# A change to a kernel

A Trainium2 kernel in raw Bass. Each change is traced through the code before it is run; then its result is given, and at the end why.

## The inputs

From the reference program:

~~~python
D_MODEL = 1024
BATCH = 1
SEQ = 256
DEPTH = 2
DN_HEAD_DIM = 128
DN_HEADS = D_MODEL // (2 * DN_HEAD_DIM)
DN_WIDTH = DN_HEADS * DN_HEAD_DIM
DN_CONV = 5
DN_CHUNK = 64
HG_EXPAND = 128
HG_HEAD_DIM = 128
HG_HEADS = D_MODEL // (2 * HG_HEAD_DIM)
HG_KEY_WIDTH = HG_HEADS * HG_EXPAND
HG_VAL_WIDTH = HG_HEADS * HG_HEAD_DIM
HG_CHUNK = 32
D_FF = 2816
FFN_CONV = 3
EPS = 1e-6
IN_SIZES = (3 * DN_WIDTH, DN_WIDTH, 2 * DN_HEADS, 2 * DN_HEADS,
            HG_KEY_WIDTH, HG_KEY_WIDTH, HG_KEY_WIDTH, HG_VAL_WIDTH, HG_VAL_WIDTH,
            D_MODEL, D_MODEL)
IN_COLS = 4 * DN_WIDTH + 4 * DN_HEADS + 3 * HG_KEY_WIDTH + 2 * HG_VAL_WIDTH + 2 * D_MODEL
HEAD_DIM = 64
N_HEADS = D_MODEL // HEAD_DIM
A_KV_HEADS = 4
CMP_BLOCK = 32
CMP_STRIDE = 16
CMP_HIDDEN = 256
SEL_BLOCK = 64
N_SELECT = 16
WINDOW_A = 512
QUERY_BLOCK = 128
B_KV_HEADS = 2
WINDOW_B = 128
N_A_LAYERS = max(1, DEPTH // 2)
CONV_WIDTH = 3
ROPE_THETA = 10000.0
NEG = -1e30
FORCE = 1e6
def setup_inputs(seed=0):
    out = dict(first_inputs(seed))
    for name, value in second_inputs(seed + 1).items():
        if name != "x":
            out[name + "_2"] = value
    return out
def setup_inputs(seed=0):
    import zlib
    import numpy as np
    out = dict(_drawn_inputs(seed))
    spreads = {}
    factors = {'dn_norm': 4.406,
     'hg_norm': 4.816,
     'ffn_conv_bias': 3.147,
     'norm_attn_2': 6.011,
     'norm_ffn_2': 2.77,
     'kv_norm_2': 8.0,
     'b_sinks_2': 9.368,
     'ffn_conv_b_2': 2.82,
     'final_norm_2': 8.061}
    for name, (base, spread) in spreads.items():
        noise = np.random.default_rng([zlib.crc32(name.encode()), seed]).standard_normal(out[name].shape)
        drawn = base * np.exp(spread * noise) if base else spread * noise
        out[name] = jnp.asarray(drawn.astype(out[name].dtype))
    for name, factor in factors.items():
        out[name] = (out[name] * factor).astype(out[name].dtype)
    return out
~~~

## The kernel

This version passes the check below. Parts that the changes do not touch are left out, as marked.

~~~python
import numpy as np
from contextlib import ExitStack
import concourse.bass as bass
from concourse import mybir
F = mybir.dt.float32
R = mybir.dt.float32r
U8 = mybir.dt.uint8
ALU = mybir.AluOpType
ACT = mybir.ActivationFunctionType
AX = mybir.AxisListType.X
NEG = -1e30
EPS = 1e-6
NRAW = 3
NWS = 3
DFF_T = 22
def par_layout():
    at, n = {}, 0
    for name, w in [("mix_norm", 16), ("ffn_norm", 16), ("final_norm", 8), ("norm_attn_2", 16),
                    ("norm_ffn_2", 16), ("kv_norm_2", 8), ("final_norm_2", 8), ("dn_conv", 120),
                    ("dn_norm", 2), ("hg_norm", 2), ("lb", 16), ("ffn_conv", 132), ("ffn_conv_bias", 44),
                    ("ffn_conv_w_2", 264), ("ffn_conv_b_2", 88), ("a_log", 16), ("dt_bias", 16),
                    ("sinks", 16), ("pe_k", 16), ("pe_v", 16)]:
        at[name] = n
        n += w
    return at, n
CN = {n: i * 128 for i, n in enumerate(
    ["ident", "TU", "TL", "MF", "MZ", "MB", "MP", "ROT"])}
CN_COS, CN_SIN = 8 * 128, 8 * 128 + 256
CN_CC, CN_CS = 8 * 128 + 512, 8 * 128 + 527
CN_CM, CN_CV = 8 * 128 + 542, 8 * 128 + 542 + 32
CN_W = CN_CV + 32
class Sem:
    def __init__(self, handle):
        self.h, self.n = handle, 0
class Queue:
    def __init__(self, sem):
        self.s, self.items = Sem(sem), []
    def put(self, fn, *deps, inc=True):
        if inc:
            self.s.n += 1
        self.items.append((deps, fn, (self.s.h, 1) if inc else None))
        return (self.s, self.s.n)
    def dma(self, fn, sem, *deps):
        sem.n += 16
        self.items.append((deps, fn, (sem.h, 16)))
        return (sem, sem.n)
    def now(self):
        return (self.s, self.s.n)
    def emit(self, eng):
        seen = {}
        def wait(d):
            if d is None:
                return
            if isinstance(d, list):
                for x in d:
                    wait(x)
                return
            s, v = d
            if v > seen.get(id(s), 0):
                seen[id(s)] = v
                eng.wait_ge(s.h, v)
# ... lines 62 to 67 left out
def program(nc, a, stop=None, tap=None):
    P_AT, P_W = par_layout()
    ctx = ExitStack()
    with ctx:
        def sb(name, w, dt=F):
            return ctx.enter_context(nc.sbuf_tensor(name, [128, w], dt))
        def new_sem(name):
            return ctx.enter_context(nc.semaphore(name))
        WH, WL = sb("WH", NWS * 2048, R), sb("WL", NWS * 2048, R)
        RAW = sb("RAW", NRAW * 2048)
        XH, XL = sb("XH", 2048, R), sb("XL", 2048, R)
        X = sb("X", 2048)
        C = sb("C", CN_W)
        PR = sb("PR", P_W)
        MK = sb("MK", 21 * 128, U8)
        M16 = sb("M16", 3 * 128, mybir.dt.bfloat16)
        id16, mb16, mp16 = (M16[:, 128 * j:128 * j + 128] for j in range(3))
        SM = sb("SM", 512)
        ONES = sb("ONES", 128)
        SB = sb("SB", 13312)
        with nc.sbuf_tensor("SA", [128, 11280], F) as SA:
            pass
        INH, INL = sb("INH", 22 * 256, R), sb("INL", 22 * 256, R)
        PS = [ctx.enter_context(nc.psum_tensor(f"PS{i}", [128, 512], F)) for i in range(8)]
        V, A, G, T, D = (Queue(new_sem(n)) for n in ("s_v", "s_a", "s_g", "s_t", "s_d"))
# ... lines 93 to 99 left out
        def par(name, i=0, n=1):
            return PR[:, P_AT[name] + i:P_AT[name] + i + n]
        def cn(name, w=128):
            return C[:, CN[name]:CN[name] + w]
        ident, ones = cn("ident"), ONES[:, :]
        def v3(x, n):
            return x.rearrange("p (a b) -> p a b", a=n)
        def fence():
            return [V.now(), A.now(), G.now(), T.now()]
        def tt(out, x, y, op, *deps, q=V):
            return q.put(lambda e: e.tensor_tensor(out, x, y, op), *deps)
        def ts(out, x, s1, s2, op0, op1=None, *deps, q=V):
            if op1 is None:
                return q.put(lambda e: e.tensor_scalar(out, x, s1, None, op0), *deps)
            return q.put(lambda e: e.tensor_scalar(out, x, s1, s2, op0, op1), *deps)
        def stt(out, x, s, y, op0, op1, *deps):
            return V.put(lambda e: e.scalar_tensor_tensor(out=out, in0=x, scalar=s, in1=y, op0=op0, op1=op1), *deps)
        def cp(out, x, *deps, q=V):
            if q is A:
                return A.put(lambda e: e.copy(out, x), *deps)
            return q.put(lambda e: e.tensor_copy(out, x), *deps)
        def act(out, x, f, *deps, bias=0.0, scale=1.0, acc=None):
            if acc is not None:
                return A.put(lambda e: e.activation(out, x, f, bias=bias, scale=scale, accum_out=acc), *deps)
            return A.put(lambda e: e.activation(out, x, f, bias=bias, scale=scale), *deps)
        def tables(name):
            A.put(lambda e: e.preload_act_table_set(name), inc=False)
        def mm(out, l, r, start, stop, *deps, inc=False):
            return T.put(lambda e: e.matmul(out, l, r, start=start, stop=stop, skip_group_check=True), *deps, inc=inc)
        def tr(out, x, *deps, inc=False, k=128):
            return T.put(lambda e: e.transpose(out, x, ident[0:k, 0:k]), *deps, inc=inc)
        free = [(i, None) for i in range(8)]
        def bank():
            i, deps = free.pop(0)
            return i, PS[i], deps
        def give(i, *deps):
            free.append((i, list(deps)))
        plan = []
        def mix_plan(l):
            w = a[f"w_in{l}"]
            order = [0, 1, 2, 3, 4, 5, "ab", 8, 9, 10, 11, 12, 13, 14, 15, 6, 7, 16, 17] + list(range(18, 26))
            for c in order:
                plan.append((a[f"w_ab{l}"] if c == "ab" else w[c], 128 if c == "ab" else 2048))
            for j in range(2):
                plan.append((a[f"w_bdn{l}"][j], 2048))
                plan.append((a[f"w_bhg{l}"][j], 2048))
            for c in range(4):
                plan.append((a[f"w_out{l}"][c], 2048))
        def ffn_plan(up, down):
            for c in range(11):
                plan.append((up[c], 2048))
                plan.append((up[11 + c], 2048))
            for c in range(11):
                plan.append((down[c], 2048))
# ... lines 154 to 157 left out
        for c in [4, 5, 6, 7, "w0", 8, "w1", 9, "w2", 10, "w3", 0, 1, 2, 3]:
            if c in ("w0", "w1", "w2", "w3"):
                as_is.add(len(plan))
                plan.append((a["cmp_w1"][int(c[1])], 2048))
            else:
# ... lines 163 to 175 left out
        def load_to(c):
            while st["load"] <= min(c, len(plan) - 1):
                i = st["load"]
                if i >= NRAW and i - NRAW not in read_at:
                    return
                src, w = plan[i]
                s = i % NRAW
                loaded[i] = D.dma(lambda e, o=RAW[:, s * 2048:s * 2048 + w], r=src: e.dma_start(o, r),
                                  s_raw[s], read_at.get(i - NRAW))
                st["load"] += 1
        def split_to(c):
            while st["split"] <= min(c, len(plan) - 1):
                i = st["split"]
                st["split"] += 1
# ... lines 190 to 202 left out
                def low(i=i, lo=lo, raw=raw, h=h, t1=t1, war=war):
                    t2 = V.put(lambda e: e.tensor_tensor(lo, raw, h.bitcast(F), ALU.subtract), t1, loaded[i], war)
                    halves[i] = [t1, t2]
                    read_at[i] = [t1, t2]
                    load_to(i + NRAW)
# ... lines 208 to 211 left out
        def chunk(ahead=NWS - 1):
            i = st["use"]
            st["use"] += 1
            split_to(i + ahead)
            s = (pair_of[i] % NWS) * 2048
            return i, WH[:, s:s + plan[i][1]], WL[:, s:s + plan[i][1]], halves[i]
        def chunk_as_is():
            i = st["use"]
            st["use"] += 1
            split_to(i + NWS - 1)
            s = (i % NRAW) * 2048
            return i, RAW[:, s:s + plan[i][1]], loaded[i]
        def done(i, tok):
            if i in as_is:
                read_at[i] = [tok]
                load_to(st["split"] - 1 + NRAW)
            else:
                pe_read[i] = [tok]
        def split_act(src, hi, lo, *deps):
            t1 = A.put(lambda e: e.copy(hi, src), *deps)
            return [t1, V.put(lambda e: e.tensor_tensor(lo, src, hi.bitcast(F), ALU.subtract), t1, *deps)]
        def tri(out, pairs, deps, inc_last, kdeps=None):
            n = len(pairs)
            tok = None
            for k, (lh, ll, rh, rl) in enumerate(pairs):
                mm(out, lh, rh, k == 0, False, *deps, kdeps[k] if kdeps else None)
                deps = []
                mm(out, lh, rl, False, False)
                last = k == n - 1
                tok = mm(out, ll, rh, False, last, inc=last and inc_last)
            return tok
        def feat(nk, xh, xl, xdeps, width=256, xo=0):
            i, wh, wl, wd = chunk()
            out = []
            n = width // 128
            for g in range(0, n, 2):
                b, ps, bd = bank()
                for k in range(nk):
                    x = slice((xo + k) * 256, (xo + k) * 256 + 256)
                    for j in range(2):
                        s = slice(k * width + (g + j) * 128, k * width + (g + j) * 128 + 128)
                        o = ps[:, j * 256:j * 256 + 256]
                        mm(o, wh[:, s], xh[:, x], k == 0 and j == 0, False, wd, bd, xdeps[xo + k])
                        mm(o, wh[:, s], xl[:, x], False, False)
                        tok = mm(o, wl[:, s], xh[:, x], False, k == nk - 1, inc=k == nk - 1 and j == 1)
                out.append((b, ps, tok))
            done(i, tok)
            return out
        def tokm(nk, xh, xl, xdeps, width=256):
            i, wh, wl, wd = chunk()
            b, ps, bd = bank()
            for j in range(2):
                pairs = []
                for k in range(nk):
                    s = slice(k * width, k * width + width)
                    x = slice(k * 256 + j * 128, k * 256 + j * 128 + 128)
                    pairs.append((xh[:, x], xl[:, x], wh[:, s], wl[:, s]))
                tok = tri(ps[:, j * 256:j * 256 + width], pairs, [wd, bd], j == 1, xdeps)
            done(i, tok)
            return b, ps, tok
        def narrow(nk, xh, xl, xdeps, width, buf, *war):
            i, wh, wl, wd = chunk()
            b, ps, bd = bank()
            pairs = []
            for k in range(nk):
                s, x = slice(k * width, k * width + width), slice(k * 256, k * 256 + 256)
                pairs.append((wh[:, s], wl[:, s], xh[:, x], xl[:, x]))
            tok = tri(ps[0:width, 0:256], pairs, [wd, bd], True, xdeps)
            done(i, tok)
            t = cp(buf, ps[0:width, 0:256], tok, *war, q=A)
            give(b, t)
            return t
        def turned(width, buf, dep):
            b, ps, bd = bank()
            for j in range(2):
                tok = tr(ps[:, j * width:j * width + width], buf[:, j * 128:j * 128 + 128], dep, bd, inc=j == 1, k=width)
            return b, v3(ps[:, 0:2 * width], 2), tok
        MKF = SB[:, 4096:6784]
        tc = [D.dma(lambda e, o=X[:, 512 * n:512 * n + 512], r=a["xt"][:, 512 * n:512 * n + 512]: e.dma_start(o, r), s_x[n])
              for n in range(4)]
        t_par = D.dma(lambda e: e.dma_start(PR[:, :], a["par"]), s_par)
        load_to(0)
        t_cn = D.dma(lambda e: e.dma_start(C[:, :], a["cn"]), s_c)
        load_to(1)
        t_mkf = D.dma(lambda e: e.dma_start(MKF, a["mk"]), s_mk)
        eps = SM[:, 0:1]
        LB = SM[:, 8:24]
        OML = SM[:, 24:40]
        t_eps = V.put(lambda e: e.memset(eps, EPS))
        t_one = V.put(lambda e: e.memset(ones, 1.0))
        for q in (V, A):
            q.items.append(([t_par], lambda e: None, None))
        tables("natural_log_exp_and_others")
        def masks():
            for q in (V, A, T):
                q.items.append(([t_cn], lambda e: None, None))
            t = V.put(lambda e: e.tensor_copy(MK[:, :], MKF), t_mkf)
            for j, n in enumerate(("ident", "MB", "MP")):
                t = V.put(lambda e, j=j, n=n: e.tensor_copy(M16[:, 128 * j:128 * j + 128], cn(n)))
            return t
        rs = SM[:, 256:512]
        SQ = [SB[:, 512 * n:512 * n + 512] for n in range(4)]
        nrm = {}
        def sq_start():
            nrm["bank"] = bank()
            nrm["free"] = fence()
            nrm["n"] = 0
            nrm["pend"] = []
        def sq_add(xs, dep):
            n = nrm["n"]
            t = act(SQ[n], X[:, xs], ACT.Square, dep, nrm["free"])
            nrm["pend"].append((n, t))
            nrm["n"] += 1
        def sq_flush():
            b, ps, bd = nrm["bank"]
            for n, t in nrm["pend"]:
                sq = SQ[n]
                mm(ps[:, 0:256], ones, sq[:, 0:256], n == 0, False, t, bd)
                nrm["tok"] = mm(ps[:, 0:256], ones, sq[:, 256:512], False, n == 3, inc=n == 3)
            nrm["pend"] = []
        def rms():
            sq_flush()
            b, ps, bd = nrm["bank"]
            t = act(rs, ps[:, 0:256], ACT.Ln, nrm["tok"], t_eps, V.now(), bias=eps, scale=1.0 / 1024)
            give(b, t)
            return act(rs, rs, ACT.Exp, t, scale=-0.5)
        def normed(wname, wi, t_rs, xdeps, war, war_hn=None):
            hn = SB[:, 2048:4096]
            sl = [slice(k * 256, k * 256 + 256) for k in range(8)]
            th, tl = [], []
            def low(k):
                tl.append(V.put(lambda e: e.tensor_tensor(XL[:, sl[k]], hn[:, sl[k]], XH[:, sl[k]].bitcast(F),
                                                          ALU.subtract), th[k], war))
            for k in range(8):
                t1 = stt(hn[:, sl[k]], X[:, sl[k]], par(wname, wi * 8 + k), rs, ALU.mult, ALU.mult, t_rs, xdeps, war_hn or war)
                th.append(A.put(lambda e, k=k: e.copy(XH[:, sl[k]], hn[:, sl[k]]), t1, war))
                if k:
                    low(k - 1)
                if k == 3 and st["use"] == 0:
                    split_to(1)
            low(7)
            return [[x, y] for x, y in zip(th, tl)]
        def norm(wname, wi, xdeps):
            war = [T.now(), V.now(), A.now()]
            t = rms()
            return normed(wname, wi, t, xdeps, war)
        def add_x(outs, f0, half=False):
            toks = []
            for n, (b, ps, tok) in enumerate(outs):
                s = slice((f0 + 2 * n) * 256, (f0 + 2 * n) * 256 + 512)
                if half:
                    t = stt(X[:, s], ps[:, :], 0.5, X[:, s], ALU.mult, ALU.add, tok)
                else:
                    t = tt(X[:, s], X[:, s], ps[:, :], ALU.add, tok)
                give(b, t)
                toks.append(t)
                sq_add(s, t)
            return toks
        def project(xdeps, half=False):
            tx = []
            sq_start()
            for c in range(4):
                r = feat(8, XH, XL, xdeps)
                sq_flush()
                tx += add_x(r, 2 * c, half)
            return tx
        q_, k_, vt = SA[:, 0:1024], SA[:, 1024:2048], SA[:, 2048:3072]
        it, hq = SA[:, 3072:4096], SA[:, 4096:5120]
        bb = SA[:, 5120:5120 + 8 * 258].rearrange("p (c t) -> p c t", c=8)
        kk_ = SA[:, 7184:9232]
        vf = SA[:, 9232:10256]
        ZR = [SA[:, 9232:10256], SA[:, 10256:11280], SA[:, 0:1024]]
        ATd, ATc, QKT = SB[:, 0:2048], SB[:, 2048:3072], SB[:, 3072:6144]
        XI, XT = SB[:, 6144:8192], SB[:, 8192:10240]
        YBs = [SB[:, 10240:10752], SB[:, 10752:11264], SA[:, 1024:1536], SA[:, 1536:2048]]
        att = SB[:, 11264:13312]
        def lower_bounds():
            lb = PR[:, P_AT["lb"]:P_AT["lb"] + 16]
            w = SM[:, 136:200]
            m, e, s = w[:, 0:8], w[:, 8:24], w[:, 24:32]
            t = tt(m, lb[:, 0:8], lb[:, 8:16], ALU.max)
            for j in range(2):
                tj = tt(e[:, 8 * j:8 * j + 8], lb[:, 8 * j:8 * j + 8], m, ALU.subtract, t)
            t = act(e, e, ACT.Exp, tj)
            t = tt(s, e[:, 0:8], e[:, 8:16], ALU.add, t)
            t = V.put(lambda e_: e_.reciprocal(s, s), t)
            for j in range(2):
                tj = tt(e[:, 8 * j:8 * j + 8], e[:, 8 * j:8 * j + 8], s, ALU.mult, t)
            t = tt(w[:, 32:40], e[:, 0:8], e[:, 8:16], ALU.add, tj)
            tt(LB[:, 0:8], e[:, 0:8], e[:, 0:8], ALU.subtract, t)
            t = tt(LB[:, 8:16], w[:, 32:40], e[:, 0:8], ALU.subtract, t)
            t = ts(LB, LB, 0.0, 1.0, ALU.max, ALU.min, t)
            return ts(OML, LB, -1.0, 1.0, ALU.mult, ALU.add, t)
        lbs = []
        def mixer(l, xdeps):
# ... lines 407 to 412 left out
            def finish():
                c, cv, dst, tl = late.pop(0)
                t_qkv.append(act(dst, cv, ACT.Silu, tl, f0))
                if c < 4:
                    sx = slice(c * 512, c * 512 + 512)
                    ssq.append(act(XT[:, sx], qk[:, sx], ACT.Square, t_qkv[c], f0))
            def norms(ns):
                for n in ns:
                    b, ps, bd = bank()
                    nb.append((b, ps, mm(ps[:, :], ones, XT[:, n * 512:n * 512 + 512], True, True, ssq[n], bd, inc=True)))
            for c in range(6):
                (b, ps, tok), = feat(8, XH, XL, xh)
# ... lines 425 to 431 left out
                for sh in (0, 1, 3, 4):
                    o = sh - 2
                    lo, hi = max(0, -o), min(256, 256 - o)
                    for h in range(2):
                        w = par("dn_conv", l * 60 + sh * 12 + 2 * c + h)
                        out = cv[:, h * 256 + lo:h * 256 + hi]
                        tl[h] = stt(out, ps[:, h * 256 + lo + o:h * 256 + hi + o], w, out, ALU.mult, ALU.add, tl[h])
                give(b, tl[0], tl[1])
                if c:
# ... lines 441 to 468 left out
            nea = sg[:, 96:104]
            t1 = act(w1, pv[:, :, 0:8], ACT.Exp, tok, f0, scale=-1.0)
            t1 = ts(w1, w1, 1.0, None, ALU.add, None, t1)
            t1 = V.put(lambda e: e.reciprocal(beta, w1), t1)
            t_beta = ts(nbeta, beta, -1.0, None, ALU.mult, None, t1)
            dtb = par("dt_bias", l * 8, 8).unsqueeze(1).to_broadcast([128, 2, 8])
            t2 = tt(w2, pv[:, :, 8:16], dtb, ALU.add, tok, f0)
            give(b, t1, t2)
            t1 = ts(w1, w2, -1.0, None, ALU.mult, None, t2, t_beta)
            t1 = tt(w1, w1, w2, ALU.min, t1)
            t1 = act(w1, w1, ACT.Exp, t1)
            t1 = act(w1, w1, ACT.Ln, t1, bias=1.0)
            t1 = stt(w2, w2, 0.0, w1, ALU.max, ALU.add, t1)
            t3 = act(nea, par("a_log", l * 8, 8), ACT.Exp, f0)
            t3 = ts(nea, nea, -1.0, None, ALU.mult, None, t3)
# ... lines 484 to 487 left out
            mm(gcp[:, 0, 0:4], cn("TU"), g[:, 0, 0:4], True, True, t_g, bd)
            mm(gcp[:, 1, 0:4], ones, g[:, 0, 0:4], True, False)
            mm(gcp[:, 1, 0:4], cn("TU"), g[:, 1, 0:4], False, True)
            mm(gcp[:, 1, 4:8], cn("TL"), g[:, 1, 4:8], True, True)
            mm(gcp[:, 0, 4:8], ones, g[:, 1, 4:8], True, False)
            tok = mm(gcp[:, 0, 4:8], cn("TL"), g[:, 0, 4:8], False, True, inc=True)
            t_gc = cp(gc, gcp, tok)
# ... lines 495 to 500 left out
            for n in (0, 2, 1, 3):
                b, ps, tok = nb[n]
                sx = slice(n * 512, n * 512 + 512)
                t = act(rq[:, sx], ps[:, :], ACT.Ln, tok, t_eps, f0, bias=eps)
                give(b, t)
                tr1[n] = act(rq[:, sx], rq[:, sx], ACT.Exp, t, scale=-0.5)
            t_k = []
            zb = V.put(lambda e: e.memset(bb[:, :, 0:1], 0.0), f0)
            HT = [[SB[:, 6144 + 512 * (3 * n + m):6656 + 512 * (3 * n + m)] for m in range(3)] for n in range(1)]
            HT.append([SB[:, 7680:8192], SB[:, 10240:10752], SB[:, 10752:11264]])
            def forget(c, r):
# ... lines 512 to 516 left out
                def logs():
                    te = act(E_, E_, ACT.Exp, t)
                    t1 = act(L1, E_, ACT.Ln, te, war, bias=1.0)
                    for j in range(2):
                        i = 2 * c + j
                        s1 = slice(j * 256, j * 256 + 256)
                        t2 = act(L2[:, s1], E_[:, s1], ACT.Ln, te, war, t_lb, bias=1.0, scale=LB[:, l * 8 + i:l * 8 + i + 1])
                    return t1, t2
                def rest(t1, t2):
                    t3 = tt(L2, L2, L1, ALU.subtract, t2, t1)
                    tr_ = act(L1, L1, ACT.Exp, t3, scale=-1.0)
                    for j in range(2):
                        i = 2 * c + j
                        s1 = slice(j * 256, j * 256 + 256)
                        V.put(lambda e, i=i, s1=s1: e.tensor_tensor_scan(
                            bb[:, i, 1:257], onesrow, L2[:, s1], 0.0, ALU.mult, ALU.add), t3, f0, zb)
                    for j in range(2):
                        i = 2 * c + j
                        s1 = slice(j * 256, j * 256 + 256)
                        t_k.append(stt(kk_[:, i * 256:i * 256 + 256], E_[:, s1], OML[:, l * 8 + i:l * 8 + i + 1],
                                       L1[:, s1], ALU.mult, ALU.mult, tr_, f0))
                return logs, rest
            logs, rest = forget(0, r0)
            lg = logs()
            tq, tk = [], []
            def unit(n):
                sx, sk = slice(n * 512, n * 512 + 512), slice(1024 + n * 512, 1536 + n * 512)
                tq.append(stt(q_[:, sx], q_[:, sx], 128.0 ** -0.5, rq[:, sx], ALU.mult, ALU.mult, tr1[n]))
                tk.append(tt(k_[:, sx], k_[:, sx], rq[:, sk], ALU.mult, tr1[n + 2]))
            unit(0)
            rest(*lg)
            unit(1)
            t_vt = []
            for j in range(2):
                b, ps, bd = bank()
                for h in range(4):
                    tok = tr(ps[:, h * 128:h * 128 + 128], vf[:, h * 256 + j * 128:h * 256 + j * 128 + 128], t_qkv[4:], bd, inc=h == 3)
                t = cp(vt[:, j * 512:j * 512 + 512], ps[:, :], tok, f0, q=A)
                give(b, t)
                t_vt.append(t)
            t_vf = tok
            Dm = [att[:, 384 * n:384 * n + 384] for n in range(4)]
            dfree = [[tq, tk]] * 4
            ATdv = ATd.rearrange("p (d j h n) -> p d j h n", d=2, j=2, h=4)
            ATcv = ATc.rearrange("p (d h n) -> p d h n", d=2, h=4)
            QKv = QKT.rearrange("p (d h n) -> p d h n", d=2, h=4)
            f1 = [V.now(), A.now()]
            def dn_setup(h, between):
                bg, pg, bgd = bank()
                bq, pq, bqd = bank()
                for s in range(2):
                    ks = k_[:, h * 256 + s * 128:h * 256 + s * 128 + 128]
                    mm(pg[:, s * 256:s * 256 + 256], ks, k_[:, h * 256:h * 256 + 256], True, True, tk[h // 2], bgd)
                    tgq = mm(pq[:, s * 256:s * 256 + 256], ks, q_[:, h * 256:h * 256 + 256], True, True, tq[h // 2], bqd, inc=s == 1)
                rows = []
                for d in range(2):
                    c = 4 * d + h
                    b, ps, bd = bank()
                    x, o, tri_, lo, hi = (0, 1, "TU", slice(0, 128), slice(128, 256)) if d == 0 else \
                        (1, 0, "TL", slice(128, 256), slice(0, 128))
                    mm(ps[:, lo], gB[:, x, c], cn(tri_), True, True, t_gB, bd)
                    mm(ps[:, hi], gB[:, x, c], ones, True, False)
                    rows.append((b, ps, mm(ps[:, hi], gB[:, o, c], cn(tri_), False, True, inc=True)))
                tes = []
# ... lines 581 to 593 left out
                for d in range(2):
# ... lines 595 to 607 left out
                    dfree[c % 2 + 2 * d] = [t4]
                give(bg, V.now())
                give(bq, V.now())
                return lg
            t_it = []
            def it_chunk(c):
                b, ps, tok = tokm(8, XH, XL, xh)
                t = cp(v3(it, 2)[:, :, c * 256:c * 256 + 256], v3(ps[:, :], 2), tok, f0, q=A)
                give(b, t)
                t_it.append(t)
            rn = r1
            for h in range(4):
                logs, rest = forget(h + 1, rn) if h < 3 else (None, None)
                def between():
                    st["hold"] = True
                    r = feat(8, XH, XL, xh) if h < 2 else it_chunk(h - 2)
                    st["hold"] = False
                    return r, logs() if logs else None
# ... lines 626 to 629 left out
                if rest:
                    rest(*lg)
            t_bb = V.now()
            t_at = V.now()
            MKv = MK[:, :].rearrange("p (k l n) -> p k l n", k=3, l=7)
            XIv, XTv = (x.rearrange("p (g h n) -> p g h n", g=4, h=4) for x in (XI, XT))
# ... lines 636 to 643 left out
            def mask(kind, lv):
                return MKv[:, kind, lv].unsqueeze(1).to_broadcast([128, 4, 128])
            def cpred(out, m, data, *deps):
                return V.put(lambda e: e.copy_predicated(out, m, data), *deps)
            def place(out, ps, kind, lv, tok, *deps):
                if lv < 5 or (kind == 2 and lv == 5):
                    return cpred(out, mask(kind, lv), ps, tok, *deps)
                B = 2 << lv
                hf = B // 2
                for b0 in range(0, 128, B):
                    lo, hi = slice(b0, b0 + hf), slice(b0 + hf, b0 + B)
                    for rows, cols in ([(hi, lo)] if kind == 0 else [(lo, hi)] if kind == 1 else [(lo, hi), (hi, lo)]):
                        t = cp(out[rows, :, cols], ps[rows, :, cols], tok, *deps, q=A)
                return t
            def dn_first(g4):
                d = g4 // 2
                b, ps, bd = bank()
                for h in range(4):
                    tok = tr(ps[:, h * 128:h * 128 + 128], ATg[:, g4, h], t_at, bd, inc=h == 3)
                t2 = cpred(XTv[:, g4], mask(1 - d, 0), ATg[:, g4], t_at, t_x[g4])
                t1 = cpred(XIv[:, g4], mask(d, 0), v3(ps[:, :], 4), tok, t_x[g4])
                give(b, t1)
                t_x[g4] = [t1, t2]
            ylast = [None] * 4
            def dn_y(g4, lv):
                b, ps, bd = bank()
                for h in range(4):
                    tok = mm(ps[:, h * 128:h * 128 + 128], ATg[:, g4, h], XIv[:, g4, h], True, True, t_x[g4], bd, inc=h == 3)
                ty = cp(YBv[g4], v3(ps[:, :], 4), tok, ylast[g4], f2, q=A)
                give(b, ty)
                return ty
# ... lines 675 to 693 left out
            def cut(x, B):
                return x.rearrange("p (h n b) -> p h n b", h=4, b=B)
            def hg_exp(n):
                if n >= len(items):
                    return
                kind, lv = items[n]
                z = ZR[n % 3]
                B = 2 << lv
# ... lines 702 to 711 left out
            def hg_mul(n):
                if n >= len(items):
                    return
                kind, lv = items[n]
# ... lines 716 to 719 left out
                B = 2 << lv
# ... lines 721 to 724 left out
            def hg_mm(n):
                if n >= len(items) or items[n][0] == 0:
                    return
                lv = items[n][1]
# ... lines 729 to 743 left out
            def hg_step(n):
                hg_mm(n)
                hg_exp(n + 2)
                hg_mul(n + 1)
# ... lines 748 to 788 left out
            W = ATd.rearrange("p (d j h n) -> p d j h n", d=2, j=2, h=4)
            TM = [YBv[0], YBv[1]]
# ... lines 791 to 795 left out
            def zproj(c):
                (b, ps, tok), = feat(8, XH, XL, xh)
                t = cp(zg[:, c * 512:c * 512 + 512], ps[:, :], tok, f3, q=A)
                give(b, t)
                t_z.append(t)
            def o_hg(p):
                b, ps, bd = bank()
                for hh in range(2):
                    h = 2 * p + hh
                    o = ps[:, hh * 256:hh * 256 + 256]
                    for s in range(2):
                        tok = mm(o, itv[:, s, h], attv[:, h, s], s == 0, s == 1, t_att, cross, t_it, bd, inc=hh == 1 and s == 1)
                t = cp(O[:, 1024 + p * 512:1536 + p * 512], ps[:, :], tok, f3, q=A)
                give(b, t)
                t_o.append(t)
            def w_solve(d, j, rhs, dep):
                b, ps, bd = bank()
                for h in range(4):
                    tok = mm(ps[:, h * 128:h * 128 + 128], XTv[:, 2 * d + j, h], rhs[:, h], True, True, dep, t_x[2 * d + j], bd, inc=h == 3)
                tw[d, j] = cp(W[:, d, j], v3(ps[:, :], 4), tok, f3, q=A)
                give(b, tw[d, j])
# ... lines 817 to 820 left out
            for d in range(2):
                b, ps, bd = bank()
                for h in range(4):
                    tok = mm(ps[:, h * 128:h * 128 + 128], ATcv[:, d, h], W[:, d, d, h], True, True, tw[d, d], bd, inc=h == 3)
                t = tt(TM[d], v3(ps[:, :], 4), vtv[:, 1 - d], ALU.add, tok, f3)
                give(b, t)
                t_m.append(t)
# ... lines 828 to 847 left out
            sqo = att
            t_sq = [act(sqo[:, s], O[:, s], ACT.Square, t_o, T.now()) for s in (slice(1024, 2048), slice(0, 1024))]
            zproj(2)
            t_r = [None] * 4
            for c in (2, 3, 0, 1):
                s = slice(c * 512, c * 512 + 512)
                b, ps, bd = bank()
                tok = mm(ps[:, :], ones, sqo[:, s], True, True, t_sq[0 if c > 1 else 1], bd, inc=True)
                t = act(rr[:, s], ps[:, :], ACT.Ln, tok, t_eps, f3, tw[1, 0], tw[0, 1], bias=eps, scale=1.0 / 128)
                give(b, t)
                t_r[c] = act(rr[:, s], rr[:, s], ACT.Exp, t, scale=-0.5)
            zproj(3)
            tables("silu_and_others")
# ... lines 861 to 864 left out
            for c in range(8):
                (b, ps, tok), = feat(8, XH, XL, xh)
                if c < 4:
# ... lines 868 to 872 left out
                    t_y += split_act(O[:, s], INH[:, s], INL[:, s], t, t_or, f3)
                t = act(gt[c // 4][:, (c % 4) * 512:(c % 4) * 512 + 512], ps[:, :], ACT.Tanh, tok, t_or, scale=0.5)
                give(b, t)
                t_gt.append(t)
            xfree = [T.now()]
            tmp = [SB[:, 4096:4608], SB[:, 4608:5120]]
            tmpf = [t_or, t_or]
            t_mg = []
            for c in range(2):
                r1 = feat(4, INH, INL, [t_y] * 8, width=512)
                tas = []
                for n in range(2):
                    s = slice((4 * c + 2 * n) * 256, (4 * c + 2 * n) * 256 + 512)
                    b1, p1, k1 = r1[n]
                    tas.append(stt(gt[0][:, s], gt[0][:, s], 1.0, p1[:, :], ALU.add, ALU.mult, t_gt, k1))
                    give(b1, tas[n])
                r2 = feat(4, INH, INL, [t_y] * 8, width=512, xo=4)
                hs = []
                for n in range(2):
                    s = slice((4 * c + 2 * n) * 256, (4 * c + 2 * n) * 256 + 512)
                    b2, p2, k2 = r2[n]
                    tb = stt(gt[1][:, s], gt[1][:, s], 1.0, p2[:, :], ALU.add, ALU.mult, t_gt, k2)
                    give(b2, tb)
                    td = tt(tmp[n], gt[0][:, s], gt[1][:, s], ALU.add, tas[n], tb, tmpf[n])
                    hs.append((td, A.put(lambda e, s=s, n=n: e.copy(XH[:, s], tmp[n]), td, xfree)))
                for n in range(2):
# ... lines 899 to 906 left out
        def down(t_in):
            banks = [bank() for _ in range(4)]
            sq_start()
            for c in range(11):
# ... lines 911 to 913 left out
                for kk, f in order:
                    k = 2 * c + kk
                    xs = slice(k * 256, k * 256 + 256)
                    ws = slice(kk * 1024 + f * 128, kk * 1024 + f * 128 + 128)
                    _, ps, bd = banks[f // 2][:3]
                    o = ps[:, (f % 2) * 256:(f % 2) * 256 + 256]
                    first = k == 0 and f % 2 == 0
                    mm(o, wh[:, ws], INH[:, xs], first, False, wd, bd if k == 0 else None, t_in[k])
                    mm(o, wh[:, ws], INL[:, xs], False, False)
                    last = k == 21
                    tok = mm(o, wl[:, ws], INH[:, xs], False, last, inc=(f == 7 and kk == 1) or (last and f % 2 == 1))
                    if last and f % 2 == 1:
                        banks[f // 2] = banks[f // 2] + (tok,)
                done(i, tok)
            return add_x([(b, ps, tok) for b, ps, _, tok in banks], 0)
        def conv_bank(out, ps, offs, ws, biases, deps, war):
            for h in range(2):
                t = act(out[:, h * 256:h * 256 + 256], ps[:, h * 256:h * 256 + 256], ACT.Identity, deps, war,
                        bias=biases[h], scale=ws[h][0])
            toks = [t, t]
            for n in (1, 2):
                o = offs[n]
                lo, hi = max(0, -o), min(256, 256 - o)
                for h in range(2):
                    b = h * 256
                    toks[h] = stt(out[:, b + lo:b + hi], ps[:, b + lo + o:b + hi + o], ws[h][n],
                                  out[:, b + lo:b + hi], ALU.mult, ALU.add, toks[h])
            return toks
        def ffn1(l, xdeps):
            xh = norm("ffn_norm", l, xdeps)
# ... lines 944 to 976 left out
            def gate():
                c, w, t, tu = late.pop(0)
                t = tt(w[:, 1024:1536], w[:, 1024:1536], w[:, 512:1024], ALU.mult, t, tu)
                s = slice(c * 512, c * 512 + 512)
                r = split_act(w[:, 1024:1536], INH[:, s], INL[:, s], t, f0)
                bfree[c % 3] = [r]
                t_in[2 * c] = t_in[2 * c + 1] = r
# ... lines 984 to 986 left out
                if c == 10:
                    split_to(st["use"] + 2)
                w = bufs[c % 3]
                tl = []
                for part, (pp, kk) in enumerate(((pa, ka), (pu, ku))):
                    fs = (part * 22 + 2 * c, part * 22 + 2 * c + 1)
                    tl += conv_bank(w[:, part * 512:part * 512 + 512], pp, (0, -1, -2),
                                    [[par("ffn_conv_w_2", l * 132 + j * 44 + f) for j in (2, 1, 0)] for f in fs],
                                    [par("ffn_conv_b_2", l * 44 + f) for f in fs], kk, bfree[c % 3])
                give(ba, *tl[:2])
                give(bu, *tl[2:])
                t = act(w[:, 1024:1536], w[:, 0:512], ACT.Silu, tl[:2], bfree[c % 3])
                late.append((c, w, t, tl[2:]))
                if c:
                    gate()
            gate()
            tables("natural_log_exp_and_others")
            return down(t_in)
        def scale_x(wname, xdeps, dst=X):
            t = rms()
            toks = []
            if dst is X:
                sq_start()
            for k in range(8):
                s = slice(k * 256, k * 256 + 256)
                toks.append(stt(dst[:, s], X[:, s], par(wname, k), rs, ALU.mult, ALU.mult, t, xdeps))
                if dst is X and k % 2:
                    sq_add(slice(k * 256 - 256, k * 256 + 256), toks)
            return toks
        COS, SIN = C[:, CN_COS:CN_COS + 256], C[:, CN_SIN:CN_SIN + 256]
        def rope_tile(out, src, plain, rot, cs, sn, tmp, deps, war, n=256):
            b, ps, bd = bank()
            if plain is not None:
                mm(ps[:, 0:n], plain, src, True, True, bd, *deps)
            tok = mm(ps[:, 256:256 + n], rot, src, True, True, bd, *deps, inc=True)
            t1 = tt(tmp, ps[:, 256:256 + n], sn, ALU.mult, tok, *war)
            t2 = tt(out, ps[:, 0:n] if plain is not None else src, cs, ALU.mult, tok, *war)
            give(b, t1, t2)
            return tt(out, out, tmp, ALU.add, t1, t2)
        Q = SA[:, 0:2048]
        KS = SA[:, 2048:3072]
        KW = SA[:, 3072:4096]
        VS = SA[:, 4096:5120]
        VW = SA[:, 5120:6144]
        KCX, VCX = SA[:, 6144:7168 + 128], SA[:, 7296:8448]
        RAWQ = SB[:, 4096:6144]
        TMP = SB[:, 6144:7168]
        def rope_q(c, t, f0, tq):
            for i in (2 * c, 2 * c + 1):
                tq.append(rope_tile(Q[:, i * 256:i * 256 + 256], RAWQ[:, i * 256:i * 256 + 256], None, cn("ROT"),
                                    COS, SIN, TMP[:, (i % 2) * 256:(i % 2) * 256 + 256], [t], [f0, tq[i - 2] if i > 1 else None]))
        def nsa(xdeps):
            xh = norm("norm_attn_2", 0, xdeps)
            f0 = fence()
            kc_raw, vc_raw = SB[:, 7168:7680], SB[:, 7680:8192]
            ks_raw, kw_raw = SB[:, 8192:8704], SB[:, 8704:9216]
            CD = SA[:, 8960:9472]
# ... lines 1044 to 1054 left out
            CX = [SA[:, 6144:6144 + 960], SA[:, 7168:7168 + 960]]
            t_cx = [[], []]
            def cmp_in(n, raw, tk):
                pe = par("pe_k" if n == 0 else "pe_v", 0, 16).unsqueeze(2).to_broadcast([128, 16, 15])
                cx = CX[n].rearrange("p (q c) -> p q c", q=16)
                for g in range(4):
                    b, ps, bd = bank()
                    tok = mm(ps[:, 0:256], (d0, d1)[g % 2], raw[:, (g // 2) * 256:(g // 2) * 256 + 256], True, True, tk, t_cd, bd, inc=True)
                    pv = ps[:, 0:256].rearrange("p (i q) -> p q i", q=16)
                    t1 = tt(cx[0:64, :, g * 15:g * 15 + 15], pv[0:64, :, 0:15], pe[0:64], ALU.add, tok, f0)
                    t2 = tt(cx[64:128, :, g * 15:g * 15 + 15], pv[64:128, :, 1:16], pe[64:128], ALU.add, tok, f0)
                    give(b, t1, t2)
                    t_cx[n] += [t1, t2]
            hid = SB[:, 10240:10240 + 240]
            kcr, KCc, tmpc = SB[:, 10720:10780], SB[:, 10784:10844], SB[:, 10848:10908]
            HT_ = [SB[0:60, 11424 + 256 * n:11680 + 256 * n] for n in range(2)]
            KC = SB[:, 11936:12064]
            KCv = KC.rearrange("p (g r n) -> p g r n", g=4, r=2)
            t_kc0 = V.put(lambda e: e.memset(KC, 0.0), f0)
            VC = SB[:, 10912:11424]
            t_hid, t_ht = [], []
            hbank = [bank(), bank()]
            def hidden(n, half):
                b, ps, bd = hbank[n]
                ci, wbuf, t_w = chunk_as_is()
                cx = CX[n].rearrange("p (q c) -> p q c", q=16)
                for p in range(8):
                    tok = mm(ps[0:60, 0:256], cx[:, 8 * half + p, :], wbuf[:, p * 256:p * 256 + 256],
                             half == 0 and p == 0, half == 1 and p == 7, t_w, t_cx[n], bd, inc=p == 7)
                done(ci, tok)
                if half == 0:
                    return
                t_ht.append(act(HT_[n], ps[0:60, 0:256], ACT.Gelu_apprx_tanh, tok, f0))
                give(b, t_ht[n])
            def hidden_turn(n):
                b, ps, bd = bank()
                for hd in range(2):
                    tok = tr(ps[:, hd * 60:hd * 60 + 60], HT_[n][:, hd * 128:hd * 128 + 128], t_ht[n], bd, inc=hd == 1, k=60)
                t_hid.append(cp(hid[:, n * 120:n * 120 + 120], ps[:, 0:120], tok, f0))
                give(b, t_hid[n])
            tks, tvs = [], []
            for n, (kr, K, Vv) in enumerate(((ks_raw, KS, VS), (kw_raw, KW, VW))):
# ... lines 1097 to 1116 left out
                for g in range(4):
                    r = rope_tile(K[:, g * 256:g * 256 + 256], kr[:, (g // 2) * 256:(g // 2) * 256 + 256],
                                  (d0, d1)[g % 2], (dr0, dr1)[g % 2], COS, SIN,
                                  TMP[:, (g % 2) * 256:(g % 2) * 256 + 256], [t, t_cd], [f0, V.now()])
                    tks.append(r)
            glT = SB[0:48, 9216:9472]
# ... lines 1123 to 1126 left out
            b, pv, tok = turned(48, glT, t)
            t = act(gl, pv, ACT.Exp, tok, f0, scale=-1.0)
            give(b, t)
            t = ts(gl, gl, 1.0, None, ALU.add, None, t)
            t_gl = V.put(lambda e: e.reciprocal(gl, gl), t)
            tq, traw = [], []
            def q_chunk(c):
                (b, ps, tok), = feat(8, XH, XL, xh)
                t = cp(RAWQ[:, c * 512:c * 512 + 512], ps[:, :], tok, f0, q=A)
                give(b, t)
                traw.append(t)
# ... lines 1138 to 1154 left out
            t_KC = [tt(KCv[64 * r_:64 * r_ + 64, :, r_, 0:15], v3(KCc, 4)[64 * r_:64 * r_ + 64],
                       v3(tmpc, 4)[64 * r_:64 * r_ + 64], ALU.add, t1, t2, t_kc0) for r_ in range(2)]
            b, ps, bd = bank()
            for g in range(4):
# ... lines 1159 to 1169 left out
            PC = SA[:, 8448:8448 + 512]
# ... lines 1171 to 1173 left out
            def cmp_soft():
# ... lines 1175 to 1191 left out
                yield
                t = V.put(lambda e: e.tensor_reduce(st2, o, AX, ALU.add), t, f0)
                t = V.put(lambda e: e.reciprocal(st2, st2), t)
                gv = gl.rearrange("p j (h c) -> p j h c", c=3)[:, :, :, 0]
# ... lines 1196 to 1211 left out
        def att_loop(items, Q, kvs, grp, PBs, PTs, sts, fs, tq, tks, tvs, gl, t_gl, pcv, VC, t_VC, t_pc, extra):
# ... lines 1213 to 1217 left out
            def scores(i):
                h, j = items[i]
                t_, pr, g = h // 2, (h % 2) * 64, grp(h)
                w = 128 * (j + 1)
                b, ps, bd = bank()
                for x, (K, _) in enumerate(kvs):
                    need = [tq[h // 2], tks[4 * x + g], bd]
                    o = ps[:, x * 256:x * 256 + w]
                    mm(o, Q[pr:pr + 64, t_ * 256 + j * 128:t_ * 256 + j * 128 + 128],
                       K[pr:pr + 64, g * 256:g * 256 + w], True, False, *need)
                    tok = mm(ps[:, x * 256 + w - 128:x * 256 + w], id16, mb16, False, True, inc=x == len(kvs) - 1)
                sc[i] = (b, ps, tok)
            def soft(i):
# ... lines 1231 to 1234 left out
                P = PBs[i % 4]
# ... lines 1236 to 1243 left out
            def weigh(i):
                h, j = items[i]
                w = 128 * (j + 1)
                s, P = sts[i % 4], PBs[i % 4]
                t = V.put(lambda e: e.reciprocal(s[:, 4:6], s[:, 2:4]), pe_[i])
                gv = gl[:, j, 3 * h + 1:3 * h + 3]
                t = tt(s[:, 4:6], s[:, 4:6], gv, ALU.mult, t, t_gl)
                for x in range(2):
                    tp = ts(P[:, x * 256:x * 256 + w], P[:, x * 256:x * 256 + w], s[:, 4 + x:5 + x], None, ALU.mult, None, t)
                pb[i] = tp
            def turn(i):
                h, j = items[i]
                P = PBs[i % 4]
                PT = PTs[i % 3]
# ... lines 1258 to 1271 left out
            def av(i):
# ... lines 1273 to 1275 left out
                PT = PTs[i % 3]
# ... lines 1277 to 1311 left out
        def swa(xdeps):
# ... lines 1313 to 1317 left out
            CD = SA[:, 8960:9472]
# ... lines 1319 to 1369 left out
            for i in range(16 + 5):
# ... lines 1371 to 1381 left out
                if 0 <= k < 16:
                    P, PT = PBs[k % 5], PTs[k % 3]
# ... lines 1384 to 1460 left out
        def emit(q, eng):
            q.emit(eng)
        @block.sync
        def _(e):
            emit(D, e)
        @block.tensor
        def _(e):
            emit(T, e)
        @block.scalar
        def _(e):
            emit(A, e)
        @block.vector
        def _(e):
            emit(V, e)
        @block.gpsimd
        def _(e):
            emit(G, e)
# ... lines 1478 to 1482 left out
    def put(name, m):
        cn[:, CN[name]:CN[name] + 128] = m
# ... lines 1485 to 1497 left out
    def rope(pos):
        ang = (pos.astype(f)[None, :] * inv[p % 32][:, None]).astype(f)
        return np.cos(ang).astype(f), (np.sin(ang) * sign[:, None]).astype(f)
# ... lines 1501 to 1516 left out
def chunks(w, nk, width):
    K, N = w.shape
    x = w.reshape(K // (128 * nk), nk, 128, N // width, width).transpose(0, 3, 2, 1, 4)
    return np.ascontiguousarray(x).reshape(-1, 128, nk * width)
# ... lines 1521 to 1560 left out
def kernel(**inputs):
    import concourse.bacc as _bacc
    from concourse.bass_utils import run_bass_kernel_spmd as _run
    arrays = layout(inputs)
    nc = _bacc.Bacc("TRN2", target_bir_lowering=False, num_devices=1)
    aps = {n: nc.dram_tensor(n, x.shape, mybir.dt.from_np(x.dtype), kind="ExternalInput").ap()
           for n, x in arrays.items()}
    aps["out"] = nc.dram_tensor("out", (128, 2048), F, kind="ExternalOutput").ap()
    program(nc, aps)
    r = _run(nc, [arrays], core_ids=[0])
    y = r.results[0]["out"].reshape(128, 8, 256).transpose(2, 1, 0)
    return np.ascontiguousarray(y).reshape(1, 256, 1024)
~~~

## The check

Each version is built for the chip and then run in the instruction-level simulator with its race detector on. The run must end, and the outputs must be finite and agree with the reference within bounds. A version can fail by a data race, a semaphore race, a deadlock, NaN or inf, wrong values, a read of memory that it has not written, or a refusal by the build. The simulator fills memory that was never written with NaN and refuses most reads of bytes that still belong to an earlier tile.

## Change 1, to the kernel above

~~~diff
--- before.py
+++ after.py
@@ -313,26 +313,25 @@
         SQ = [SB[:, 512 * n:512 * n + 512] for n in range(4)]
         nrm = {}
         def sq_start():
-            nrm["bank"] = bank()
             nrm["free"] = fence()
-            nrm["n"] = 0
-            nrm["pend"] = []
+            nrm["sq"] = []
+            nrm["sum"] = None
         def sq_add(xs, dep):
-            n = nrm["n"]
-            t = act(SQ[n], X[:, xs], ACT.Square, dep, nrm["free"])
-            nrm["pend"].append((n, t))
-            nrm["n"] += 1
-        def sq_flush():
-            b, ps, bd = nrm["bank"]
-            for n, t in nrm["pend"]:
-                sq = SQ[n]
-                mm(ps[:, 0:256], ones, sq[:, 0:256], n == 0, False, t, bd)
-                nrm["tok"] = mm(ps[:, 0:256], ones, sq[:, 256:512], False, n == 3, inc=n == 3)
-            nrm["pend"] = []
+            n = len(nrm["sq"])
+            nrm["sq"].append(act(SQ[n], X[:, xs], ACT.Square, dep, nrm["free"]))
+            if n:
+                sq_sum(n - 1)
+        def sq_sum(n):
+            t = nrm["sum"]
+            for h in ((1,) if n == 0 else (0, 1)):
+                t = tt(SQ[0][:, 0:256], SQ[0][:, 0:256], SQ[n][:, h * 256:h * 256 + 256], ALU.add, nrm["sq"][n], t)
+            nrm["sum"] = t
         def rms():
-            sq_flush()
-            b, ps, bd = nrm["bank"]
-            t = act(rs, ps[:, 0:256], ACT.Ln, nrm["tok"], t_eps, V.now(), bias=eps, scale=1.0 / 1024)
+            b, ps, bd = bank()
+            mm(ps[:, 0:256], ones, SQ[3][:, 0:256], True, False, nrm["sq"][3], bd)
+            mm(ps[:, 0:256], ones, SQ[3][:, 256:512], False, False)
+            tok = mm(ps[:, 0:256], ones, SQ[0][:, 0:256], False, True, nrm["sum"], inc=True)
+            t = act(rs, ps[:, 0:256], ACT.Ln, tok, t_eps, V.now(), bias=eps, scale=1.0 / 1024)
             give(b, t)
             return act(rs, rs, ACT.Exp, t, scale=-0.5)
         def normed(wname, wi, t_rs, xdeps, war, war_hn=None):
@@ -372,7 +371,6 @@
             sq_start()
             for c in range(4):
                 r = feat(8, XH, XL, xdeps)
-                sq_flush()
                 tx += add_x(r, 2 * c, half)
             return tx
         q_, k_, vt = SA[:, 0:1024], SA[:, 1024:2048], SA[:, 2048:3072]
@@ -544,8 +542,8 @@
                 tq.append(stt(q_[:, sx], q_[:, sx], 128.0 ** -0.5, rq[:, sx], ALU.mult, ALU.mult, tr1[n]))
                 tk.append(tt(k_[:, sx], k_[:, sx], rq[:, sk], ALU.mult, tr1[n + 2]))
             unit(0)
+            unit(1)
             rest(*lg)
-            unit(1)
             t_vt = []
             for j in range(2):
                 b, ps, bd = bank()
~~~

### Trace

**Step 1, the hunks in order.**
- `sq_start`: no PSUM bank is taken; `nrm` now holds `free`, `sq` (list) and `sum`.
- `sq_add`: the square still goes to `SQ[n]` on A. From n = 1 on it also calls `sq_sum(n - 1)`.
- `sq_sum`: new V adds, in place, on `SQ[0][:, 0:256]` (SB columns 0 to 255).
- `sq_flush`: removed. Its eight matmuls become three in `rms`, on a bank popped there.
- `project`: the `sq_flush()` call is removed.
- `mixer`: `unit(1)` moves ahead of `rest(*lg)` on V; no expression changes.

Partly left out: split_to, emit, forget, dn_setup, heads_kv, ffn1, ffn2, swa, run; nothing is assumed about them beyond what printed lines show.

**Step 2, is the sum complete?** The callers are counted first. `project` runs c = 0..3; `feat(8, ...)` has width 256, so n = 2 and one bank comes back; `add_x` then calls `sq_add` once, giving four. `down` passes four banks, giving four. `scale_x` calls it at k = 1, 3, 5, 7, giving four. The initial caller is not printed.

Trips by hand:
- `sq_add` n = 0: square into `SQ[0]`, list length 1, no sum.
- n = 1: square into `SQ[1]`, then `sq_sum(0)` with h in `(1,)`: `SQ[0][0:256] += SQ[0][256:512]`.
- n = 2: `sq_sum(1)` with h = 0, 1: adds `SQ[1][0:256]`, then `SQ[1][256:512]`.
- n = 3: `sq_sum(2)` adds both halves of `SQ[2]`.

`SQ[3]` is never summed on V. `rms` covers it with `SQ[3][:, 0:256]` and `SQ[3][:, 256:512]`, and adds `SQ[0][:, 0:256]`. All eight 256-column pieces are counted once. The half `SQ[0][256:512]` is not multiplied again, so there is no double count. The ones matrix sums partitions as before, and scale 1/1024 still fits 8 × 128 features.

**Step 3, are the V adds ordered against the squares and each other?** The call is `tt(..., ALU.add, nrm["sq"][n], t)`. For n = 0 the wait is the A token of square 0, which wrote both halves. For n = 1 the waits are square 1 and the previous sum; inside the loop `t` is rebound, so h = 1 waits on h = 0. The Trainium skill warns that the drain does not make a same-engine read after write safe on VectorE; each link here has its own semaphore wait through `t`. `nrm["sum"]` then carries the last token, so the chain also crosses calls. With five adds in total, every one after the first waits on its predecessor. Closed by `nrm["sum"] = t`.

**Step 4, does PE read complete data?** The first matmul waits on `nrm["sq"][3]` and `bd`; the second reads the other half of the same square. The third waits on `nrm["sum"]`, which follows squares 0 to 2. The Ln waits on `tok`, the incremented third matmul. PE matmuls complete in program order, so `tok` covers the earlier two. Flags are start True, then False, False with stop: the first clears its bank's bits and the next two add on the same 256 columns. No other group uses this bank between `bank()` and `give(b, t)`.

**Step 5, could the in-place add destroy bytes another engine still uses?** Earlier users of SB 0 to 2047 include `ATd`, and the previous `rms` matmuls. The square into `SQ[0]` waits on `nrm["free"]`, the `fence()` of V, A, G and T. The V add waits on that square, so it is behind the fence as well. Previous `rms` reads are incremented by `tok`, so `T.now()` at the next `sq_start` includes them; this matters in `scale_x`, where `rms()` comes immediately before `sq_start()`. The next square into `SQ[0]` waits on a fence that includes the V sums. `normed` writes `hn` at SB 2048 to 4095, which is disjoint. The sum in `SQ[0][:, 0:256]` now must survive until `rms` in `project` too, as `SQ[3]` must. Inside `project` the printed work between writes only PSUM, X, SQ and weight slots, so nothing overwrites them.

**Step 6, waits that went with `sq_flush`.** PE used to wait on squares 0 to 2 in `project`, each after the next feat. Does anything lean on that? The feats have their own `wd, bd, xdeps`; the banks come back through `give(b, t)` with the V add that read them; X is written on V and squared on A after `dep`. For XH, `norm` takes `T.now()`, which covers the incremented last feat matmul. No printed reader depended on the removed wait.

**Step 7, banks.** One bank used to be held from `sq_start` to `rms`; now none is. In `down` four are held and given back in `add_x` before `rms`. At each `rms`, the old version had one bank reserved on top of whatever else was held, so `free` has at least that one to pop. Rotation changes bank numbers later, but every pop carries its `bd` and the printed users pass it to the first matmul.

**Step 8, a cycle?** V's sum n−1 waits on A's square n−1. That square waits on V's X update n−1, queued on V before the sum. Square n is put on A before the sum and waits only on V's update n, also already queued. Every token used was returned by an earlier put, so no cycle arises. In `scale_x` the pattern is the same: stt pair, square, then sum.

**Step 9, operand rules.** The adds are fp32 SBUF to SBUF on V, all starting at partition 0. Output and first input are the identical range, so no shifted overlap exists. Matmul operands stay fp32 in SBUF.

**Step 10, `unit(1)` before `rest(*lg)`.** `unit(1)` reads `rq` 512 to 1023 and 1536 to 2047 and writes `q_`, `k_` 512 to 1023 (SA 512 to 1023 and 1536 to 2047), waiting on `tr1[1]` and `tr1[3]`. Those tokens are made by the loop over `nb` above. `rest` writes `L2`, `L1`, `bb` (SA 5120 up) and `kk_` (SA 7184 up). The q/k ranges are disjoint from these. If `rq`, whose definition is not printed, lay under `kk_`, the move would read it earlier than the overwrite, which helps.

Does some token weaken? `tk[1]` formerly came after `rest`'s V work; now it comes before. Its printed user `dfree = [[tq, tk]] * 4` guards `Dm` in `att`, SB 11264 to 13311. `forget(0)` has its scratch in `HT`: the printed slots lie in 6144 to 8191 and 10240 to 11263, clear of `att`. `f1 = [V.now(), A.now()]` is taken after both, so it still covers `rest`. Inside `rest`, waits `t3, f0, zb` and `tr_` are its own. A's order does not change, since `unit` puts nothing on A.

**Step 11, weighing.** No fault stands. The riskiest new access is V's in-place write of `SQ[0][:, 0:256]` followed by the PE read in `rms`; it is closed by `mm(ps[:, 0:256], ones, SQ[0][:, 0:256], False, True, nrm["sum"], inc=True)` and the `t` chain. What remains is an unseen caller of `sq_flush` or an unseen use of `tk`; the printed lines give no sign of either. The forecast is that the version passes.

Verdict before the run: it passes the check (chance of passing: 89 in 100).

### Result

The version deadlocked.

~~~text
DeadlockException: Deadlock detected!
simulate(): machine quiescent with 20 timeline(s) still parked — deadlock:
  Core 0: ACT waits for DVE, DVE waits for ACT.
  Core 0: ACT is stuck at I-15588 (EventSemaphore, just before kernel.py:124): s_v (Sem100) is 971 and must be >= 973. DVE I-18577 (TensorTensor, kernel.py:110) would add 1, but DVE is stuck at it; 938 more instructions would add to it.
  Core 0: DVE is stuck at I-18577 (TensorTensor, kernel.py:110): s_a (Sem101) is 649 and must be >= 650. ACT I-15590 (Activation, kernel.py:124) would add 1, but comes 2 instructions after I-15588, where ACT is stuck; 511 more instructions would add to it.
  Core 0: PL is stuck at I-20457 (EventSemaphore): barrier_Pool_Activation_PE_DVE_SP_gather (Sem96) is 0 and must be >= 4. ACT I-20448 (Drain, just after kernel.py:124) would add 1, but comes 609 instructions after I-15588, w
~~~

## Trying a fix

DVE at 971 is stuck in a tt, wanting s_a 650; ACT at 649, which must deliver 650, wants s_v 973 before an activation. In scale_x, sq_add receives the list toks itself. Queue.emit walks it after it has all eight tokens, so square 0 waits for every stt. V's order is stt 0 to 3, sum 0, stt 4, stt 5. With stt 3 at 971, sum 0 is 972 and stt 4 is 973: sum 0 waits for square 0, square 0 for stt 4 behind it. The added sq_sum(n - 1) call set this off. The message's last line is cut; PL only waits at the barrier. A repair can freeze each square's dependencies before that sum. The caller is the place: project passes single tokens.

~~~diff
--- before.py
+++ after.py
@@ -1010,5 +1010,5 @@
                 toks.append(stt(dst[:, s], X[:, s], par(wname, k), rs, ALU.mult, ALU.mult, t, xdeps))
                 if dst is X and k % 2:
-                    sq_add(slice(k * 256 - 256, k * 256 + 256), toks)
+                    sq_add(slice(k * 256 - 256, k * 256 + 256), toks[-2:])
             return toks
         COS, SIN = C[:, CN_COS:CN_COS + 256], C[:, CN_SIN:CN_SIN + 256]
~~~

toks[-2:] is a new list holding only the two stt tokens that wrote the square's 512 columns. Both precede every sum that waits on that square, so the cycle is gone and its reads of X stay covered. No count or space changes. The remaining risk is an unprinted caller that overwrites SQ before rms, now that PE reads it late, or that passes another growing list; the printed callers show neither. Chance of passing: 87 in 100.

The patched version passed the check.

The pass confirms that the cycle is gone and that no second fault shows in the check; the patched version was not run on a chip. The patch cures the fault: each square still waits for the two `stt` that write its columns. It gives up no part of the change, and the printed lines show no second place to mend. No run tested the move of `unit(1)` alone, so that hunk is not proven by itself.

## Why change 1 failed

The rule is that dependencies count as they stand at emission: `put` stores the list object in `self.items.append((deps, fn, ...))`, and the printed `wait` walks it later. Before the change, nothing that this loop put on V waited on one of its squares, and PE did the summing, so the grown list only delayed squares.

A chip would be harmed too: nothing can satisfy these emitted waits, a cause of hangs that the Trainium skill names on its page on debugging hangs.

The trace in hindsight. Step 8 went wrong. It said that the square "waits only on V's update n, also already queued", and that "In `scale_x` the pattern is the same". Apart from the fence in `nrm["free"]`, the first holds for `add_x`, which passes the single token `t`; `scale_x` passes the list `toks`. The "No fault stands" of step 11 rested on this and was false too.

"Every token used was returned by an earlier put" assumed, unchecked, that the dependencies are fixed when `put` is called. Writing out V's order in `scale_x` with the finished list would have given the cycle before the run.

Step 10 also called `dfree` the printed user of `tk`; the `mm` into `pg` in `dn_setup` uses `tk[h // 2]` as well.

To carry over. When a change makes one queue wait on another, check whether any dependency on either side is a list that later code still appends to, and work out the waits from its contents at emission.
